# A change to a kernel

A Trainium2 kernel in raw Bass. Each change is traced through the code before it is run; then its result is given, and at the end why.

## The inputs

From the reference program:

~~~python
D_MODEL = 1024
BATCH = 1
SEQ = 256
DEPTH = 2
CHUNK = 64
D_HEAD = 64
QBLOCK = 128
ROPE_THETA = 10000.0
EPS = 1e-6
A_HEADS = 4
A_DV = 2 * D_HEAD
B_HEADS = 8
B_LOOKBACK = 8
B_BAND = (B_LOOKBACK + 1) * CHUNK
B_MAX_REL = 256
B_REL_SIZE = CHUNK + B_MAX_REL
C_HEADS = 4
C_DV = 2 * D_HEAD
N_BRANCH = 3
D_FF = 2816
A_QK = A_HEADS * 2 * D_HEAD
A_V = A_HEADS * A_DV
B_QKV = B_HEADS * D_HEAD
C_QK = C_HEADS * D_HEAD
C_V = C_HEADS * C_DV
SPLITS = (A_QK, A_QK, A_V, B_QKV, B_QKV, B_QKV, C_QK, C_QK, C_V, C_V, N_BRANCH * D_MODEL)
IN_COLS = sum(SPLITS)
DEPTH_2 = 1
GRID_W = 64
CTX_LEN = 256
D_MIX = D_MODEL
F_WIDTH = D_MIX // 4
N_FGROUPS = 4
FGROUP_DIM = F_WIDTH // N_FGROUPS
SSD_WIDTH = D_MIX - F_WIDTH
SSD_HEAD_DIM = 64
SSD_HEADS = SSD_WIDTH // SSD_HEAD_DIM
SSD_GROUPS = 4
HEADS_PER_GROUP = SSD_HEADS // SSD_GROUPS
D_STATE = 128
BC_WIDTH = SSD_GROUPS * D_STATE
CONV_DIM = SSD_WIDTH + 2 * BC_WIDTH
D_CONV = 7
CHUNK_2 = 128
XBC_OFF = F_WIDTH + SSD_WIDTH
def setup_inputs(seed=0):
    out = dict(first_inputs(seed))
    for name, value in second_inputs(seed + 1).items():
        if name != "x":
            out[name + "_2"] = value
    return out
def setup_inputs(seed=0):
    import zlib
    import numpy as np
    out = dict(_drawn_inputs(seed))
    spreads = {}
    factors = {'ffn1_norm': 3.332,
     'a_q_norm': 4.504,
     'a_k_norm': 4.52,
     'a_lambda_q1': 4.159,
     'a_subln': 4.328,
     'b_q_norm': 8.0,
     'b_k_norm': 8.0,
     'c_out_norm': 16.975,
     'ffn2_norm': 4.953,
     'b_ada_2': 13.679,
     'g_post_mix_2': 23.712,
     'g_post_ffn_2': 23.832,
     'conv_b_2': 46.529,
     'd_skip_2': 46.222,
     'g_ssd_2': 23.336,
     'a_lambda_q2': 3.685,
     'b_rel_bias': 3.731,
     'ctx_2': 8.0,
     'c_ctx_2': 7.156,
     'g_pre_mix_2': 7.481,
     'g_pre_ffn_2': 6.224,
     'a_log_2': 3.793}
    for name, (base, spread) in spreads.items():
        noise = np.random.default_rng([zlib.crc32(name.encode()), seed]).standard_normal(out[name].shape)
        drawn = base * np.exp(spread * noise) if base else spread * noise
        out[name] = __import__('jax').numpy.asarray(drawn.astype(out[name].dtype))
    for name, factor in factors.items():
        out[name] = (out[name] * factor).astype(out[name].dtype)
    return out
~~~

## The kernel

This version passes the check below. Parts that the changes do not touch are left out, as marked.

~~~python
import math
from contextlib import ExitStack
import numpy as np
import concourse.bass as bass
from concourse import mybir
F32 = mybir.dt.float32
F32R = mybir.dt.float32r
ALU = mybir.AluOpType
ACT = mybir.ActivationFunctionType
AX = mybir.AxisListType
P = 128
D = 1024
KT = D // P
S = 256
ST = S // P
DEPTH = 2
# ... lines 17 to 22 left out
SLAB = BLK * P
FFN_SLABS = 3 * FI
NGRP = 9
PROJ0 = FFN_SLABS
GATE0 = PROJ0 + 2 * NGRP
NGATE = 12
BR0 = GATE0 + NGATE
WOUT0 = BR0 + 6
FFN20 = WOUT0 + 4
LAYER_SLABS = FFN20 + FFN_SLABS
WIN20 = 0
WIN2_SLABS = 12
WOUT20 = WIN20 + WIN2_SLABS
FFN30 = WOUT20 + 4
BLOCK2_SLABS = FFN30 + FFN_SLABS
N_SLABS = DEPTH * LAYER_SLABS + BLOCK2_SLABS
NS = 5
# ... lines 40 to 47 stand in the diff
    for g in range(N_SLABS):
        order.append((False, g))
        l, pos = divmod(g, LAYER_SLABS)
# ... lines 51 to 57 stand in the diff
    return order
STREAM = weight_stream()
PLACE = {g: i for i, (is_ada, g) in enumerate(STREAM) if not is_ada}
ADA_PLACE = {a: i for i, (is_ada, a) in enumerate(STREAM) if is_ada}
SPLITS = {g: sum(1 for h in range(g + 1) if PLACE[h] % NS == PLACE[g] % NS) for g in PLACE}
def at_least(eng, sem, n):
    if n > 0:
        eng.wait_ge(sem, n)
# ... lines 66 to 69 left out
        self.eng, self.sem, self.n = eng, sem, 0
    def done(self, ins):
        self.n += 1
        ins.then_inc(self.sem, 1)
        self.eng.wait_ge(self.sem, self.n)
# ... lines 75 to 99 left out
RB = 258
def build_program(nc, t):
    ctx = ExitStack()
    base = [1280]
    def at(name, shape, dtype, offset):
        return nc.alloc_sbuf_tensor_at(name, shape, dtype, offset=offset)
    def sb(name, shape, dtype=F32):
        size = 4 * int(np.prod(shape[1:]))
        base[0] += (size + 31) // 32 * 32
        return at(name, shape, dtype, base[0] - (size + 31) // 32 * 32)
# ... lines 110 to 113 left out
    assert ring0 % 256 == 0
    raw = sb("raw", [P, NS, SLAB])
    wlo = at("wlo", [P, NS, SLAB], F32R, ring0)
    whi = sb("whi", [P, NS, SLAB], F32R)
    xT = sb("xT", [P, KT, S])
    gains_all = sb("gains_all", [P, 3 * DEPTH * KT])
    hhi0 = operand_base()
    hhi = sb("hhi", [P, KT, S], F32R)
    hlo = sb("hlo", [P, KT, S], F32R)
    ident = sb("ident", [P, P])
# ... lines 124 to 129 stand in the diff
    t_gate = at("t_gate", [P, 512], F32, f0)
# ... lines 131 to 139 left out
    rscale = sb("rscale", [P, RB])
    g0 = operand_base()
    gate_sig = sb("gate_sig", [P, 3 * KT, S])
    relbias = at("relbias", [P, BH, S], F32, g0 + 4 * 2 * KT * S)
    a0 = base[0]
    qkA = sb("qkA", [P, ST, 2, 512])
# ... lines 146 to 148 left out
    b0 = base[0]
    qkB = sb("qkB", [P, ST, 2, 512])
    y_b = at("y_b", [P, ST, 512], F32, b0)
    c0 = base[0]
    qkC = sb("qkC", [P, ST, 2, 256])
    t0 = base[0]
    tmp = sb("tmp", [P, 2, 1024])
    score0 = at("score0", [P, 8, P], F32, t0 + 4096)
    sq = at("sq", [P, KT, S], F32, t0)
    for first in (hhi0, g0, a0, c0, t0, base[0]):
        assert first % 256 == 192, first
    hid_hi, hid_lo = ([at(f"hid_{part}{b}", [P, 2, S], F32R, at_b + 2048 * j) for b, at_b in enumerate((c0, base[0]))]
                      for j, part in enumerate(("hi", "lo")))
    qkT = sb("qkT", [P, 8, S])
    sqB = at("sqB", [P, 2, 1024], F32, base[0])
    pT = sb("pT", [P, 16, P])
# ... lines 165 to 168 left out
    assert v0 % 256 == 192
    h1hi = sb("h1hi", [P, KT, S], F32R)
    h1lo = sb("h1lo", [P, KT, S], F32R)
    vA, vB, vC, gC = (at(name, [P, ST, 512], F32, hhi0 + 4096 * j) for j, name in enumerate(("vA", "vB", "vC", "gC")))
    m_hi = at("m_hi", [P, KT, S], F32R, hhi0)
    m_lo = at("m_lo", [P, KT, S], F32R, hhi0 + 8192)
    pv = sb("pv", [P, PVN])
    rope_cos = sb("rope_cos", [P, ST, HD])
    rope_sin = sb("rope_sin", [P, ST, HD])
    cosg = sb("cosg", [P, ST, 2, HD])
    sing = sb("sing", [P, ST, 2, HD])
    decay = sb("decay", [P, CH, S])
    small = sb("small", [P, 256])
    assert base[0] <= 229344, base[0]
    spare = [g0]
    def over(name, shape, dtype=F32):
        size = 4 * int(np.prod(shape[1:]))
        spare[0] += size
        return at(name, shape, dtype, spare[0] - size)
# ... lines 188 to 192 left out
    spare[0] = (spare[0] + 31) // 32 * 32
    seg = over("seg", [P, 2, 2, 3, P])
    assert spare[0] <= a0
    yw = at("yw", [P, XC, S], F32, spare[0] - 6144)
# ... lines 197 to 202 left out
    spare[0] = a0
# ... lines 204 to 212 left out
    d0 = spare[0]
# ... lines 214 to 219 left out
    hs0 = spare[0]
# ... lines 221 to 224 left out
    assert spare[0] <= 229344, spare[0]
# ... lines 226 to 231 stand in the diff
        return small2[:, sm_at[0] - n:sm_at[0]]
# ... lines 233 to 239 left out
    ps = ctx.enter_context(nc.psum_tensor("ps", [P, 8, 512], F32))
    ps_flat = ps[:, :, :].rearrange("p b n -> p (b n)")
    def sem(name):
        return ctx.enter_context(nc.semaphore(name))
# ... lines 244 to 247 left out
    const_landed = sem("const_landed")
# ... lines 249 to 260 left out
        sem(n) for n in ("gate_scaled", "gate_evac", "sig_ready", "hid_ready", "hid_hi_ready", "hid_lo_ready"))
# ... lines 262 to 265 left out
    att_free = sem("att_free")
# ... lines 267 to 277 left out
    act_step = sem("act_step")
# ... lines 279 to 285 stand in the diff
    dtT_ready, dt_tok_done = sem("dtT_ready"), sem("dt_tok_done")
# ... lines 287 to 291 left out
    sums_done, tail_exp_ready = sem("sums_done"), sem("tail_exp_ready")
# ... lines 293 to 299 left out
    NATT = 17
    TA, SA1, SA0, TB, WA, PVA, SB1, SB0, TC, WB1, PVB1, WB0, PVB0, SC, PVC, TYAB, TYC = range(NATT)
    def slab_used(eng, g):
# ... lines 303 to 308 stand in the diff
        else:
            slab_used(eng, BLOCK2_0 + WIN20 + c // 2)
# ... lines 311 to 314 left out
    def _(sp):
# ... lines 316 to 319 left out
        def load(g):
            while loaded[0] <= PLACE[g]:
# ... lines 322 to 325 left out
                sp.dma_start(raw[:, slot, :], t["w"][i]).then_inc(landed[slot], 16)
                loaded[0] += 1
        for l in range(DEPTH):
            first = l * LAYER_SLABS
            for pos in range(LAYER_SLABS):
                if pos == PROJ0 - 6:
                    at_least(sp, y_ready, 3 * l)
                    sp.dma_start(pv[:, :], t["pv"][l]).then_inc(pv_landed, 16)
                if pos == PROJ0 + 2:
                    at_least(sp, br_evac, 6 * l)
                    sp.dma_start(relbias[:, :, :], t["relbias"][l]).then_inc(bias_landed, 16)
                if l == DEPTH - 1 and pos == FFN20 + 8:
                    sp.wait_ge(m_ready, 2 * DEPTH)
                    for dst, src in ((ctxT, "ctx"), (dft_tok, "dft_tok"), (dft_chan, "dft_chan"), (tri, "tri"), (pc, "pc")):
                        sp.dma_start(dst.ap(), t[src]).then_inc(tables_landed, 16)
                load(first + pos)
        for pos in range(BLOCK2_SLABS):
            load(BLOCK2_0 + pos)
# ... lines 344 to 348 left out
    def _(pool):
        step = Steps(pool, pool_step)
        def cut_lo(g):
            slot = PLACE[g] % NS
            pool.wait_ge(hi_done[slot], SPLITS[g])
            pool.tensor_tensor(wlo[:, slot, :], raw[:, slot, :], whi[:, slot, :].bitcast(F32),
                               ALU.subtract).then_inc(lo_done[slot], 1)
        for n in range(NF3):
            for j in range(1, 4):
                pool.wait_ge(sq_ready, 4 * n + j + 1)
                ins = pool.tensor_tensor(sq[:, 0:2, :], sq[:, 0:2, :], sq[:, 2 * j:2 * j + 2, :], ALU.add)
# ... lines 360 to 366 left out
        for pos in range(WIN20 + 2, WOUT20):
            cut_lo(BLOCK2_0 + pos)
            for c in (2 * (pos - WIN20 - 3), 2 * (pos - WIN20 - 3) + 1):
# ... lines 370 to 376 left out
        for pos in range(WOUT20, FFN30 + 2):
            cut_lo(BLOCK2_0 + pos)
    @block.scalar
    def _(act):
        step = Steps(act, act_step)
        def cut_hi(g):
            if g >= N_SLABS:
                return
            slot = PLACE[g] % NS
            act.wait_ge(landed[slot], 16 * (PLACE[g] // NS + 1))
            act.activation(whi[:, slot, :], raw[:, slot, :], ACT.Copy).then_inc(hi_done[slot], 1)
# ... lines 388 to 397 left out
        def sigmoid(v):
# ... lines 399 to 404 stand in the diff
            act.activation(rsq0[:, 0:width], rsq0[:, 0:width], ACT.Exp, scale=-0.5).then_inc(rsq_ready, 1)
        def ffn(g0, f):
# ... lines 407 to 409 left out
            def hidden_hi(i):
# ... lines 411 to 413 left out
                act.activation(hid_hi[i % 2][:, :, :], t_hid[:, :], ACT.Copy).then_inc(hid_hi_ready, 1)
# ... lines 415 to 426 left out
        act.dma_start(cvec[:, :], t["cvec"]).then_inc(cvec_landed, 16)
        act.dma_start(ones[:, :], t["ones"]).then_inc(ones_landed, 16)
        for dst, src in ((ident, "ident"), (rope_cos, "rope_cos"),
                         (rope_sin, "rope_sin"), (decay, "decay")):
            act.dma_start(dst.ap(), t[src]).then_inc(const_landed, 16)
# ... lines 432 to 436 left out
        for l in range(DEPTH):
# ... lines 438 to 445 left out
            if l == 0:
                act.wait_ge(c_low, 1)
                sigmoid(csilu[:, :]).then_inc(c_sig, 1)
# ... lines 449 to 461 left out
            def group(g):
# ... lines 463 to 475 left out
            def evacuate(stage, dst, banks):
                act.wait_ge(att_full, l * NATT + stage + 1)
                act.activation(dst, ps_flat[:, 2048:2048 + banks], ACT.Copy).then_inc(att_free, 1)
# ... lines 479 to 513 left out
            group(6)
# ... lines 515 to 517 left out
            group(7)
# ... lines 519 to 521 left out
            group(8)
# ... lines 523 to 555 left out
            act.wait_ge(att_full, l * NATT + TYAB + 1)
            act.activation(yT_hi[:, 0:8, :], ps_flat[:, 2048:4096], ACT.Copy).then_inc(yT_hi_ready, 1)
# ... lines 558 to 561 left out
            gate_exp(11)
            cut_hi(m + 34)
# ... lines 564 to 569 stand in the diff
                act.wait_ge(m_ready, 2 * l + half + 1)
                act.activation(m_hi[:, 4 * half:4 * half + 4, :], merged[:, 4 * half:4 * half + 4, :],
                               ACT.Copy).then_inc(m_hi_ready, 1)
# ... lines 573 to 575 left out
            split_piece(n + 2, 0)
            split_piece(n + 2, 1)
# ... lines 578 to 583 stand in the diff
            ffn(m, 2 * l + 1)
        act.wait_ge(tables_landed, 16 * 5)
# ... lines 586 to 590 left out
        b2 = BLOCK2_0
# ... lines 592 to 594 left out
        cut_hi(b2 + WIN20 + 2)
        rsqrt2(0, 512)
        for k in range(KT):
            act.wait_ge(h32_ready, k + 2)
            act.activation(hx_hi[:, k, :], h32[:, k, :], ACT.Copy).then_inc(hx_hi_ready, 1)
# ... lines 600 to 603 left out
        for p in range(WIN2_SLABS):
            for c in (2 * p, 2 * p + 1):
                if 1 <= c <= NCONV:
                    conv_exps(c - 1)
# ... lines 608 to 614 stand in the diff
            if p == 3:
                act.wait_ge(dt_u, 1)
                act.activation(dln, dabs, ACT.Ln).then_inc(dt_ln, 1)
        act.wait_ge(sums_done, 1)
        act.activation(tail_exp, ps[:, 6, 128:224], ACT.Exp).then_inc(tail_exp_ready, 1)
        act.wait_ge(dft1_done, 1)
        act.activation(w1[:, :, :], ps_flat[:, 0:1024], ACT.Copy).then_inc(w1_ready, 1)
        act.wait_ge(z_low, 1)
        sigmoid(zex[:, :, :]).then_inc(z_sig, 1)
        for j in range(10):
            act.wait_ge(tok_done, j + 1)
            dst = xs_tok[:, :, j * P:(j + 1) * P] if j < XC else b_tok[:, :, (j - XC) * P:(j - XC + 1) * P]
            act.activation(dst, ps[:, 4 + j % 2, :].rearrange("p (t n) -> p t n", n=P), ACT.Copy).then_inc(tok_ready, 1)
        act.wait_ge(dft2_done, 1)
        act.activation(ycat[:, 0:2, :], ps[:, 2, :], ACT.Copy).then_inc(dft_ready, 1)
        act.wait_ge(states_done, 2)
        for k in range(8):
            act.wait_ge(bc_done, k + 1)
            if k >= 2:
                act.wait_ge(y_step, k - 1)
# ... lines 635 to 642 stand in the diff
        act.wait_ge(dft_ready, 1)
        act.activation(hhi[:, 0:2, :], ycat[:, 0:2, :], ACT.Copy).then_inc(ycat_hi_ready, 1)
        rsqrt2(1, S)
        for j in range(1, 4):
            act.wait_ge(y_normed, j)
            act.activation(hhi[:, 2 * j:2 * j + 2, :], ycat[:, 2 * j:2 * j + 2, :], ACT.Copy).then_inc(ycat_hi_ready, 1)
        cut_hi(b2 + WOUT20 + 4)
        cut_hi(b2 + WOUT20 + 5)
        for j in range(4):
            slab_used(act, b2 + WOUT20 + j)
            act.activation(sq[:, 2 * j:2 * j + 2, :], ps[:, 4 + j, :], ACT.Square).then_inc(sq2_ready, 1)
        rsqrt2(2, S)
        cut_hi(b2 + FFN30 + 2)
# ... lines 656 to 659 left out
        for j in range(4):
            act.wait_ge(gx_ready, j + 1)
            act.activation(hhi[:, 2 * j:2 * j + 2, :], gx[:, j % 2, :], ACT.Copy).then_inc(h_hi_ready, 1)
        cut_hi(b2 + FFN30 + 3)
        ffn(b2 + FFN30, 2 * DEPTH)
        for j in range(4):
            if j < 3:
                act.wait_ge(acc_done, 3 * 2 * DEPTH + j + 1)
            else:
                slab_used(act, b2 + FFN30 + FFN_SLABS - 1)
# ... lines 670 to 672 left out
    def _(pe):
        def weights(g):
# ... lines 675 to 689 stand in the diff
            pe.matmul(out, w_lo, hi, start=False, stop=False, skip_group_check=skip)
            return pe.matmul(out, w_hi, lo, start=False, stop=stop, skip_group_check=skip)
        def token_sums(n, token_major):
            bank = 6 if token_major else 7
# ... lines 694 to 696 left out
            for k in range(2):
                ins = pe.matmul(ps[:, bank, 0:S], ones[:, :], sq[:, k, :], start=(k == 0), stop=(k == 1))
            if token_major:
                for tt in range(ST):
                    for k in range(2):
                        ins = pe.matmul(ps[:, bank, S + tt:S + tt + 1], sq[:, k, tt * P:(tt + 1) * P],
                                        ones[:, 0:1], start=(k == 0), stop=(k == 1))
            ins.then_inc(ssum_done, 1)
        def ffn(g0, f, n, h_hi, h_lo):
            def chunk(g, bank):
                slot = weights(g)
                for c in range(2):
                    for k in range(KT):
                        ins = block3(ps[:, bank, c * S:(c + 1) * S], slot, c * KT + k, h_hi[:, k, :],
# ... lines 711 to 722 left out
            at_least(pe, gate_evac, f * FI)
            at_least(pe, hid_ready, f * FI)
            for j in range(4):
                pe.wait_ge(h_lo_ready, 4 * n + j + 1)
                for half in range(2):
                    slot = weights(g0 + half) if j == 0 else PLACE[g0 + half] % NS
                    for c in range(2):
                        for k in (2 * j, 2 * j + 1):
                            ins = block3(ps[:, 4 + half, c * S:(c + 1) * S], slot, c * KT + k, h_hi[:, k, :], h_lo[:, k, :],
# ... lines 732 to 737 stand in the diff
                if i >= 2:
                    pe.wait_ge(gate_evac, f * FI + i - 1)
                elif f in (1, 3):
                    pe.wait_ge(mods_evac, f // 2 + 1)
# ... lines 742 to 758 left out
        for l in range(DEPTH):
# ... lines 760 to 762 left out
            def group(g):
                if g >= 2:
                    pe.wait_ge(proj_evac, NGRP * l + g - 1)
                for half in range(2):
                    slot = weights(m + PROJ0 + 2 * g + half)
                    for kk in range(4):
                        k = 4 * half + kk
                        if g == 0 and kk % 2 == 0:
                            pe.wait_ge(h_lo_ready, 4 * (n + 1) + k // 2 + 1)
                        w_hi, w_lo = (w[:, slot, kk * 512:(kk + 1) * 512] for w in (whi, wlo))
# ... lines 773 to 781 left out
            def stage(k):
                at_least(pe, att_free, l * NATT + k)
            def transposes(k, tiles):
                for j, tile in enumerate(tiles):
                    ins = pe.transpose(ps_flat[:, 2048 + j * P:2048 + (j + 1) * P], tile, ident[:, :])
# ... lines 787 to 796 left out
            def gate_slab(k):
                bank = (k + 2) % 4
# ... lines 799 to 821 left out
            if l == 0:
                pe.wait_ge(const_landed, 64)
# ... lines 824 to 896 left out
            stage(TYAB)
            pe.wait_ge(y_ready, 3 * l + 2)
            transposes(TYAB, [y[:, tt, c * P:(c + 1) * P] for y in (y_a, y_b) for c in range(4) for tt in range(ST)])
            gate_slab(10)
# ... lines 901 to 912 stand in the diff
                    stage(NATT)
                if q >= 2:
                    pe.wait_ge(br_evac, 6 * l + q - 1)
                slot = weights(m + BR0 + q)
                for mm in range(4):
                    c = (q % 2) * 1024 + mm * S
                    for k in range(4):
                        kk = 4 * (q // 2) + k
                        ins = block3(ps_flat[:, c:c + S], slot, mm * 4 + k, yT_hi[:, kk, :], yT_lo[:, kk, :],
                                     start=(k == 0), stop=(k == 3))
                ins.then_inc(used[slot], 1)
            def wout(q, half):
                slot = weights(m + WOUT0 + q) if half == 0 else PLACE[m + WOUT0 + q] % NS
                pe.wait_ge(m_lo_ready, 2 * l + half + 1)
                for c in range(2):
                    for k in range(4 * half, 4 * half + 4):
                        ins = block3(ps[:, q, c * S:(c + 1) * S], slot, c * KT + k, m_hi[:, k, :],
# ... lines 930 to 944 stand in the diff
        def sums2(k, count, bank, src, waits):
            for j in range(count):
                if j % (count // len(waits)) == 0:
                    pe.wait_ge(sq2_ready, waits[j // (count // len(waits))])
                ins = pe.matmul(ps[:, bank, 0:src.shape[2]], ones[:, :], src[:, j, :],
                                start=(j == 0), stop=(j == count - 1))
            ins.then_inc(sum2_done, 1)
        pe.wait_ge(tables_landed, 16 * 5)
        pe.wait_ge(hid_ready, 2 * DEPTH * FI)
        sums2(0, KT, 3, sq2[:, :, :], [1])
        def projection(c):
            width = 512 if c <= 10 else S
            slot = weights(BLOCK2_0 + WIN20 + c // 2)
# ... lines 958 to 975 left out
        LE, GE, GT, LT = (tri[:, j, :] for j in range(4))
# ... lines 977 to 983 stand in the diff
                    ins = pe.transpose(ps[:, 5, 24 * j:24 * j + 24], dtT[0:24, j * P:(j + 1) * P], ident[0:24, 0:24])
                ins.then_inc(dt_tok_done, 1)
            if c == 10:
# ... lines 987 to 992 left out
                for q, terms in enumerate(sums):
                    for j, (lhs, rhs) in enumerate(terms):
                        ins = pe.matmul(ps[:, 6, 128 + 12 * q:140 + 12 * q], lhs, rhs, start=(j == 0),
                                        stop=(j == len(terms) - 1))
                ins.then_inc(sums_done, 1)
        pe.wait_ge(uz_evac, 8)
        for tt in range(ST):
            for ch in range(2):
                ins = pe.matmul(ps[:, tt, ch * S:(ch + 1) * S], ycat[:, ch, tt * P:(tt + 1) * P], dft_chan[:, :, :],
                                start=True, stop=True)
        ins.then_inc(dft1_done, 1)
        for j in range(10):
# ... lines 1005 to 1008 left out
            for q in range(4):
                ins = pe.transpose(ps[:, 4 + j % 2, q * P:(q + 1) * P], src[:, q * P:(q + 1) * P], ident[:, :])
# ... lines 1011 to 1017 left out
                                    start=(tt == 0 and part == 0), stop=(tt == 1 and part == 1))
# ... lines 1019 to 1024 stand in the diff
                tok = slice(tt * P, (tt + 1) * P)
                ins = pe.matmul(ps[:, 6 + tt, g * P:(g + 1) * P], b_t[:, g, tok], c_t[:, g, tok], start=True, stop=True)
        ins.then_inc(cb_done, 1)
        def state(d, g, tiles):
            bank, col = tiles[0] + 2 * d + g // 2, (g % 2) * S
            pairs = tiles[1]
            for j, (lhs, rhs) in enumerate(pairs):
                ins = pe.matmul(ps[:, bank, col:col + 192], lhs[:, g * P:(g + 1) * P], rhs[:, g * 192:(g + 1) * 192],
# ... lines 1033 to 1046 left out
        ins.then_inc(states_done, 1)
        def decay_sums(k):
# ... lines 1049 to 1054 stand in the diff
                ins = pe.matmul(ps[:, 6 + d, 0:3 * P], ones[:, :], rows, start=True, stop=True)
            ins.then_inc(bc_done, 1)
        pe.wait_ge(h1_ready, 1)
        decay_sums(0)
# ... lines 1059 to 1064 stand in the diff
            for j in range(3):
# ... lines 1066 to 1068 left out
                for d in range(2):
                    carried = hstate[:, d, (tt if d == 0 else 1 - tt), cols]
# ... lines 1071 to 1076 stand in the diff
            for c in range(2):
# ... lines 1078 to 1086 left out
        ffn(BLOCK2_0 + FFN30, 2 * DEPTH, NF3, hhi, hlo)
        sums2(4, KT, 6, sq[:, :, :], [13, 14, 15, 16])
    @block.vector
    def _(dve):
        step = Steps(dve, dve_step)
        done = step.done
        def tt_(out, a, b, op):
            return dve.tensor_tensor(out, a, b, op)
        def newton(v, r0, s, out):
            done(tt_(s, r0, r0, ALU.mult))
            done(tt_(s, s, v, ALU.mult))
            done(dve.tensor_scalar(s, s, -0.5, 1.5, ALU.mult, ALU.add))
            return tt_(out, r0, s, ALU.mult)
        def cut_lo(g):
# ... lines 1101 to 1104 left out
            tt_(wlo[:, slot, :], raw[:, slot, :], whi[:, slot, :].bitcast(F32), ALU.subtract).then_inc(lo_done[slot], 1)
        def token_scale(n, width):
            bank = 6 if width == RB else 7
            dve.wait_ge(ssum_done, n + 1)
            dve.tensor_scalar(var[:, 0:width], ps[:, bank, 0:width], 1.0 / D, EPS, ALU.mult, ALU.add)\
               .then_inc(var_ready, 1)
# ... lines 1111 to 1120 stand in the diff
                ins = dve.scalar_tensor_tensor(h1lo[:, k, :], xT[:, k, :], gains_all[:, n * KT + k:n * KT + k + 1],
                                               h1hi[:, k, :].bitcast(F32), ALU.mult, ALU.subtract)
# ... lines 1123 to 1132 left out
        def add_ffn(g0, f):
            def update(j):
# ... lines 1135 to 1139 left out
                dve.scalar_tensor_tensor(x2, ps[:, j, :], 0.5, x2, ALU.mult, ALU.add).then_inc(x_ready, 1)
            return update
        def ffn(g0, f):
            r2b = rscale[:, 0:S].unsqueeze(1).to_broadcast([P, 2, S])
            pair = "p (a b) -> p a b"
            def gate(i):
                bank = 4 + 2 * (i % 2)
                slab_used(dve, g0 + 3 * i - 1 if i else g0)
                tt_(t_gate[:, :].rearrange(pair, a=2), ps[:, bank, :].rearrange(pair, a=2), r2b, ALU.mult)\
# ... lines 1149 to 1152 left out
            def up(i):
                bank = 5 + 2 * (i % 2)
# ... lines 1155 to 1157 left out
                tt_(t_hid[:, :], ps[:, bank, :], t_up[:, :], ALU.mult).then_inc(hid_ready, 1)
# ... lines 1159 to 1179 left out
        dve.tensor_scalar(csilu[:, :], cvec[:, :], LOWEST, None, ALU.max).then_inc(c_low, 1)
# ... lines 1181 to 1184 left out
        for l in range(DEPTH):
# ... lines 1186 to 1190 left out
            cut_lo(m + 3)
# ... lines 1192 to 1198 stand in the diff
            cut_lo(m + 2)
# ... lines 1200 to 1204 left out
            dve.wait_ge(const_landed, 64)
# ... lines 1206 to 1210 left out
            dve.tensor_reduce(lam_v, prod, AX.X, ALU.add).then_inc(lam_ready, 1)
# ... lines 1212 to 1222 left out
            done(tt_(lam, lam, lam_init, ALU.add))
            def small_rsqrt(k, width, scale):
                dve.wait_ge(step.sem, step.n)
                dve.tensor_scalar(small[:, 0:width], small[:, 0:width], scale, EPS, ALU.mult, ALU.add)\
# ... lines 1227 to 1230 left out
            def head_norm(k, qk, squares):
# ... lines 1232 to 1234 left out
                done(dve.tensor_reduce(small[:, 0:32], squares[:, :, :].rearrange("p a (h d) -> p (a h) d", d=HD), AX.X, ALU.add))
                small_rsqrt(k, 32, 1.0 / HD)
                done(tt_(heads, heads, small[:, 96:128].unsqueeze(2).to_broadcast([P, 32, HD]), ALU.mult))
            def rope(qk, tt, heads, cos, sin):
# ... lines 1239 to 1249 left out
                return tt_(x4, a4, b4, ALU.add)
# ... lines 1251 to 1270 left out
            def score_max(k, stage, score, keys, bias):
                dve.wait_ge(att_full, l * NATT + stage + 1)
# ... lines 1273 to 1277 left out
                ins.then_inc(att_free, 1)
                dve.wait_ge(att_free, l * NATT + stage + 1)
# ... lines 1280 to 1331 left out
            dve.wait_ge(att_free, l * NATT + PVA + 1)
# ... lines 1333 to 1341 left out
            def b_out(stage, tt, r):
                dve.wait_ge(att_full, l * NATT + stage + 1)
                split_h = "p (j c d) -> p j c d"
                inv = small[:, r:r + 8].rearrange("p (c j) -> p j c", c=2).unsqueeze(3).to_broadcast([P, 4, 2, HD])
                tt_(y_b[:, tt, :].rearrange(split_h, j=4, c=2), ps[:, 4, :].rearrange(split_h, j=4, c=2),
                    inv, ALU.mult).then_inc(att_free, 1)
# ... lines 1348 to 1363 left out
            dve.wait_ge(att_full, l * NATT + SC + 1)
# ... lines 1365 to 1370 left out
            ins.then_inc(att_free, 1)
# ... lines 1372 to 1374 left out
            dve.wait_ge(att_free, l * NATT + PVC + 1)
# ... lines 1376 to 1381 left out
            def transposed_lo(j, a, b):
                dve.wait_ge(yT_hi_ready, 2 * l + j + 1)
                tt_(yT_lo[:, a:b, :].rearrange("p a b -> p (a b)"), ps_flat[:, 2048:2048 + (b - a) * S],
                    yT_hi[:, a:b, :].rearrange("p a b -> p (a b)").bitcast(F32), ALU.subtract)\
                    .then_inc(att_free, 1)
# ... lines 1387 to 1393 left out
            for q in range(6):
                branch, half = q // 2, q % 2
                slab_used(dve, m + BR0 - PROJ0 + q)
# ... lines 1397 to 1401 left out
                else:
                    tt_(g, part, g, ALU.mult).then_inc(br_evac, 1)
                    dve.wait_ge(br_evac, 6 * l + q + 1)
                    ins = tt_(mg, mg, g, ALU.add)
# ... lines 1406 to 1420 left out
            wout0 = l * LAYER_SLABS + WOUT0
            def add_mixer(j):
                slab_used(dve, wout0 + j)
                x2 = xT[:, 2 * j:2 * j + 2, :].rearrange("p a b -> p (a b)")
                tt_(x2, x2, ps[:, j, :], ALU.add).then_inc(x_ready, 1)
# ... lines 1426 to 1434 left out
            add_mixer(3)
# ... lines 1436 to 1443 stand in the diff
            update(j)
# ... lines 1445 to 1447 left out
        def norm2_start(k, bank, width, channels):
            dve.wait_ge(sum2_done, k + 1)
            dve.tensor_scalar(var2[:, 0:width], ps[:, bank, 0:width], 1.0 / channels, EPS, ALU.mult, ALU.add)\
# ... lines 1451 to 1454 left out
        def norm2(k, bank, width, channels):
            norm2_start(k, bank, width, channels)
            norm2_end(k, width)
        def normalise(first, last):
            for k in range(first, last):
                for v, src in enumerate((xT, ctxT)):
                    ins = tt_(h32[:, k, v * S:(v + 1) * S], src[:, k, :], r2[:, v * S:(v + 1) * S], ALU.mult)
            done(ins)
# ... lines 1463 to 1471 stand in the diff
        done(dve.tensor_scalar(amix, mods[:, KT:2 * KT, :], 1.0, None, ALU.add))
        done(tt_(amix, amix, vec2("g_pre_mix").unsqueeze(2).to_broadcast([P, KT, 2]), ALU.mult))
        for k in range(KT):
            for v in range(2):
                h = h32[:, k, v * S:(v + 1) * S]
                ins = dve.tensor_scalar(h, h, amix[:, k, v:v + 1], mods[:, k, v:v + 1], ALU.mult, ALU.add)
# ... lines 1478 to 1482 left out
        def conv(j):
# ... lines 1484 to 1489 left out
            done(dve.tensor_scalar(dst[:, 0:width], src[:, 0:width], conv_w[:, j, half:half + 1], conv_b[:, j:j + 1],
                                   ALU.mult, ALU.add))
            x_src, x_dst = (v[:, 0:S].rearrange("p (r n) -> p r n", n=ROW) for v in (src, dst))
            for d in (-3, -2, -1, 1, 2, 3):
# ... lines 1494 to 1496 left out
                ins = dve.scalar_tensor_tensor(to, x_src[:, :, lo + d:ROW + hi + d], w, to, ALU.mult, ALU.add)
                if width == 512:
                    to = dst[:, S + lo:512 + hi]
                    ins = dve.scalar_tensor_tensor(to, src[:, S + lo + d:512 + hi + d], w, to, ALU.mult, ALU.add)
# ... lines 1501 to 1507 left out
        for j in range(NCONV):
            conv(j)
            if j == 2:
                dve.wait_ge(dt_tok_done, 1)
                done(tt_(dv.rearrange("p (t n) -> p t n", n=24), ps[:, 5, 0:96].rearrange("p (t n) -> p t n", n=24),
                         vec2("dt_bias").unsqueeze(1).to_broadcast([P, 4, 24]), ALU.add))
                dve.scalar_tensor_tensor(dabs, dv, -1.0, dv, ALU.mult, ALU.max).then_inc(dt_abs, 1)
            if j == 4:
                dve.wait_ge(dt_exp, 1)
                dve.tensor_scalar(dabs, du, 1.0, None, ALU.add).then_inc(dt_u, 1)
            if j == 6:
                dve.wait_ge(dt_ln, 1)
                done(dve.tensor_scalar(dabs, dabs, -1.0, None, ALU.add))
                done(dve.tensor_scalar(dt_, dabs, 0.0, None, ALU.is_equal))
                tt_(dabs, dabs, dt_, ALU.add)
                done(tt_(dln, dln, dt_, ALU.add))
# ... lines 1524 to 1526 left out
                done(dve.scalar_tensor_tensor(dt_, dv, 0.0, dln, ALU.max, ALU.add))
                dve.wait_ge(a_exp, 1)
# ... lines 1529 to 1535 stand in the diff
        done(tt_(ycat[:, 2:, :], ycat[:, 2:, :], zex[:, :, :], ALU.mult))
        dve.wait_ge(sums_done, 1)
        dve.wait_ge(tail_exp_ready, 1)
# ... lines 1539 to 1561 left out
        def state_of(bank):
            return ps[:, bank:bank + 2, :].rearrange("p b (g n) -> p (b g) n", n=S)[:, :, 0:192]
# ... lines 1564 to 1572 left out
        for d in range(2):
            ins = tt_(by_group(hstate[:, d, 1, :]), by_group(hstate[:, d, 1, :]), state_of(4 + 2 * d), ALU.add)
# ... lines 1575 to 1604 left out
        for j in range(XC // 2):
            for m in (2 * j, 2 * j + 1):
                ins = dve.scalar_tensor_tensor(yw[:, m, :], xs_t[:, m, 0:S], vec2("d_skip")[:, m:m + 1],
                                               ps_flat[:, m * S:(m + 1) * S], ALU.mult, ALU.add)
            done(ins)
            y2 = ycat[:, 2 * j + 2:2 * j + 4, :]
# ... lines 1611 to 1617 stand in the diff
        done(tt_(gffn, mods[:, 5 * KT:6 * KT, 0], vec2("g_post_ffn"), ALU.mult))
        norm2_end(1, S)
# ... lines 1620 to 1632 left out
        def gated_add(banks, gate, signal):
            for j in range(4):
# ... lines 1635 to 1639 left out
                tt_(x2, x2, gated[:, 2 * j:2 * j + 2, :], ALU.add).then_inc(signal, 1)
# ... lines 1641 to 1649 left out
        for j in range(4):
# ... lines 1651 to 1656 left out
            for c in range(2):
                k = 2 * j + c
                g_ = gx[:, j % 2, c * S:(c + 1) * S]
                ins = dve.tensor_scalar(g_, g_, affn[:, k:k + 1], mods[:, 3 * KT + k, 0:1], ALU.mult, ALU.add)
# ... lines 1661 to 1664 left out
        cut_lo(BLOCK2_0 + FFN30 + 2)
        cut_lo(BLOCK2_0 + FFN30 + 3)
        ffn(BLOCK2_0 + FFN30, 2 * DEPTH)
# ... lines 1668 to 1670 left out
def slab_blocks(w, chunks_first=True):
    k, m = w.shape[0] // P, w.shape[1] // P
    b = w.reshape(k, P, m, P)
    order = (1, 2, 0, 3) if chunks_first else (1, 0, 2, 3)
    return b.transpose(order).reshape(P, k * m // BLK, SLAB).transpose(1, 0, 2)
def ffn_stream(gate, up, down):
    g, u = slab_blocks(gate), slab_blocks(up)
    d = slab_blocks(down, chunks_first=False)
# ... lines 1679 to 1683 left out
def wide_slabs(w):
    return list(w.reshape(2, 4, P, 512).transpose(0, 2, 1, 3).reshape(2, P, SLAB))
def cols_on_partitions(v):
    return v.reshape(-1, P).T
def layer_stream(a, l):
# ... lines 1689 to 1691 left out
    for name in ("aq", "ak", "bq", "bk", "av", "cqk", "bv", "cv", "cg"):
        out += wide_slabs(w[:, start[name]:start[name] + 512])
    out += list(slab_blocks(w[:, 4608:]))
    for name in ("w_branch_a", "w_branch_b", "w_branch_c"):
        out += list(slab_blocks(a[name][l]))
    out += list(slab_blocks(a["w_out"][l]))
    out += ffn_stream(a["ffn2_w_gate"][l], a["ffn2_w_up"][l], a["ffn2_w_down"][l])
    assert len(out) == LAYER_SLABS
    return out
def block2_stream(a):
# ... lines 1702 to 1705 left out
    out = list(slab_blocks(cols))
    out += list(slab_blocks(a["w_out_2"][0]))
    out += ffn_stream(a["w_gate_2"][0], a["w_up_2"][0], a["w_down_2"][0])
    assert len(out) == BLOCK2_SLABS
    return out
def lay_out(a):
    f = np.float32
    out = {"x": a["x"][0].T.reshape(KT, P, S).transpose(1, 0, 2)}
    slabs = []
# ... lines 1715 to 1721 stand in the diff
    swap = np.r_[HD // 2:HD, 0:HD // 2]
    rows = []
    for l in range(DEPTH):
# ... lines 1725 to 1730 left out
    out["pv"] = np.broadcast_to(np.stack(rows)[:, None, :], (DEPTH, P, PVN))
# ... lines 1732 to 1749 left out
    row, col = np.arange(P)[:, None], np.arange(P)[None, :]
    out["tri"] = np.stack([row <= col, row >= col, row > col, row < col], axis=1).astype(f)
    rep = lambda v: np.broadcast_to(v.reshape(1, -1), (P, v.size))
    out["cvec"] = np.stack([cols_on_partitions(a["c_2"][0]), cols_on_partitions(a["c_ctx_2"])], axis=2).reshape(P, -1)
# ... lines 1754 to 1759 left out
    out["ident"] = np.eye(P, dtype=f)
# ... lines 1761 to 1775 left out
~~~

## The check

Each version is built for the chip and then run in the instruction-level simulator with its race detector on. The run must end, and the outputs must be finite and agree with the reference within bounds. A version can fail by a data race, a semaphore race, a deadlock, NaN or inf, wrong values, a read of memory that it has not written, or a refusal by the build. The simulator fills memory that was never written with NaN and refuses most reads of bytes that still belong to an earlier tile. The race detector takes semaphore waits and drains, with what follows from them, as order. Queue order serves between TensorE's matmuls and transposes, except in the row-tile case below; on another engine it does not order a compute instruction's write after an earlier compute instruction's read, whatever the distance. It also counts as data races, when nothing orders them, two engines on one PSUM bank and 32-partition quadrant, reads included; two matmuls from different row tiles of one tiling mode into one bank and quadrant; and two Pool instructions in which different Q7 cores both read or both write the same 16 partitions, the cores being counted from each operand's start partition. A wait on an engine's compute instruction covers its earlier compute instructions. Most reads of SBUF or PSUM bytes last written under another tensor's name are refused, padding included.

## Change 1, to the kernel above

~~~diff
--- before.py
+++ after.py
@@ -40,8 +40,9 @@
 BLOCK2_0 = DEPTH * LAYER_SLABS
 NF3 = 3 * DEPTH
 N_ADA = 24
-ADA_LAYER = 6
-ADA_AT = (GATE0 + 11, GATE0 + 11, BR0 + 2, BR0 + 5, WOUT0 + 1, WOUT0 + 2)
+ADA_LAYER = 4
+ADA_AT = (GATE0 + 11, BR0 + 2, BR0 + 5, WOUT0 + 2)
+ADA_AT2 = tuple(range(WIN2_SLABS)) + 4 * (WIN2_SLABS - 1,)
 def weight_stream():
     order = []
     ada = 0
@@ -51,7 +52,7 @@
         if l < DEPTH:
             count = ADA_AT.count(pos)
         else:
-            count = int(g - BLOCK2_0 < WIN2_SLABS)
+            count = ADA_AT2.count(g - BLOCK2_0)
         order += [(True, ada + i) for i in range(count)]
         ada += count
     assert ada == N_ADA
@@ -124,6 +125,8 @@
     ones = sb("ones", [P, P])
     cvec = sb("cvec", [P, 2 * KT])
     csilu = sb("csilu", [P, 2 * KT])
+    c_pad = sb("c_pad", [P, KT, 32])
+    sel = sb("sel", [P, 2])
     mods_raw = sb("mods_raw", [P, 2 * N_ADA, 2])
     f0 = base[0]
     base[0] += 8192
@@ -226,6 +229,9 @@
     hx_hi = at("hx_hi", [P, KT, 512], F32R, hhi0)
     xs_tok = at("xs_tok", [P, 4, 768], F32, hhi0)
     w1 = at("w1", [P, ST, 512], F32, hhi0 + 12288)
+    ada_rows = [at(f"ada_rows{j}", [P, 2, 512], F32, first)
+                for j, first in enumerate((b0 + 4096, spare[0]))]
+    assert spare[0] + 4096 <= 229344
     sm_at = [0]
     def part2(n):
         sm_at[0] += n
@@ -279,7 +285,7 @@
     tables_landed = sem("tables_landed")
     c_low, c_sig, c_ready = sem("c_low"), sem("c_sig"), sem("c_ready")
     z_low, z_sig = sem("z_low"), sem("z_sig")
-    mods_evac = sem("mods_evac")
+    mods_evac, mods_summed, rows_evac = sem("mods_evac"), sem("mods_summed"), sem("rows_evac")
     sq2_ready, sum2_done, var2_ready, rsq2_ready = (sem(n) for n in ("sq2_ready", "sum2_done", "var2_ready", "rsq2_ready"))
     h32_ready, hx_hi_ready, hx_lo_ready = sem("h32_ready"), sem("hx_hi_ready"), sem("hx_lo_ready")
     proj2_done = sem("proj2_done")
@@ -303,6 +309,8 @@
         eng.wait_ge(used[PLACE[g] % NS], PLACE[g] // NS + 1)
     def ada_used(eng, a):
         eng.wait_ge(used[ADA_PLACE[a] % NS], ADA_PLACE[a] // NS + 1)
+    def ada_row(group):
+        return ada_rows[int(group >= 2 * DEPTH)][:, group % 2, :]
     def wait_chunk(eng, c):
         if c % 2 == 0 and c < 22:
             eng.wait_ge(proj2_done, c // 2 + 1)
@@ -399,6 +407,11 @@
             step.done(act.activation(v, v, ACT.Exp, scale=-1.0))
             step.done(act.activation(v, v, ACT.Ln, bias=1.0))
             return act.activation(v, v, ACT.Exp, scale=-1.0)
+        def ada_evacuate(group, bank):
+            ada_used(act, 2 * group + 1)
+            if group >= 2:
+                act.wait_ge(mods_summed, group - 1)
+            act.activation(ada_row(group), ps[:, bank, :], ACT.Copy).then_inc(rows_evac, 1)
         def token_rsqrt(n, width):
             act.wait_ge(var_ready, n + 1)
             step.done(act.activation(rsq0[:, 0:width], var[:, 0:width], ACT.Ln))
@@ -564,6 +577,7 @@
             cut_hi(m + 35)
             act.wait_ge(att_full, l * NATT + TYC + 1)
             act.activation(yT_hi[:, 8:12, :], ps_flat[:, 2048:3072], ACT.Copy).then_inc(yT_hi_ready, 1)
+            ada_evacuate(2 * l, 6)
             cut_hi(m + 36)
             cut_hi(m + 37)
             for half in range(2):
@@ -578,6 +592,7 @@
             cut_hi(m + 1)
             split_piece(n + 2, 2)
             split_piece(n + 2, 3)
+            ada_evacuate(2 * l + 1, 7)
             cut_hi(m + 2)
             cut_hi(m + 3)
             token_rsqrt(n + 2, S)
@@ -608,7 +623,10 @@
                 elif 15 <= c < 23:
                     wait_chunk(act, c)
                     act.activation(ycat[:, c - 15, :], ps[:, c % 4, 0:S], ACT.Copy).then_inc(uz_evac, 1)
-            cut_hi(b2 + WIN20 + p + 3)
+            if 3 <= p + 2 < WIN2_SLABS:
+                cut_hi(b2 + WIN20 + p + 2)
+            if p % 2 == 1:
+                ada_evacuate(2 * DEPTH + p // 2, 7)
             if p == 2:
                 act.wait_ge(dt_abs, 1)
                 act.activation(du, dabs, ACT.Exp, scale=-1.0).then_inc(dt_exp, 1)
@@ -635,8 +653,10 @@
             for bank, dst, signal in ((6, ce, ce_exp), (4, seg, seg_exp)):
                 act.activation(dst[:, k % 2, :, :, :].rearrange("p d h n -> p d (h n)"), ps[:, bank:bank + 2, 0:384],
                                ACT.Exp).then_inc(signal, 1)
-            if k == 0:
-                cut_hi(b2 + WOUT20 + 3)
+            if k in (3, 7):
+                ada_evacuate(10 + k // 4, 3)
+            if k % 2 == 1:
+                cut_hi(b2 + WOUT20 + k // 2)
         for j in range(XC // 2):
             act.wait_ge(y_gated, j + 1)
             act.activation(yw[:, 2 * j:2 * j + 2, :], ycat[:, 2 * j + 2:2 * j + 4, :], ACT.Square).then_inc(sq2_ready, 1)
@@ -675,15 +695,23 @@
             slot = PLACE[g] % NS
             pe.wait_ge(lo_done[slot], SPLITS[g])
             return slot
-        def ada(a, bank, col):
+        def ada(a, bank):
             slot = ADA_PLACE[a] % NS
             pe.wait_ge(landed[slot], 16 * (ADA_PLACE[a] // NS + 1))
-            for c in range(2):
-                for k in range(KT):
-                    b = c * KT + k
-                    ins = pe.matmul(ps[:, bank, col + 2 * c:col + 2 * c + 2], raw[:, slot, b * P:(b + 1) * P],
-                                    csilu[:, 2 * k:2 * k + 2], start=(k == 0), stop=(k == KT - 1))
+            if a % 2 == 0:
+                at_least(pe, rows_evac, a // 2)
+            for kk in range(4):
+                k = 4 * (a % 2) + kk
+                ins = pe.matmul(ps[32 * kk:32 * kk + 32, bank, :], c_pad[:, k, :], raw[:, slot, kk * 512:(kk + 1) * 512],
+                                start=(a % 2 == 0), stop=(a % 2 == 1), tile_position=(0, 32 * kk))
             ins.then_inc(used[slot], 1)
+        def ada_sum(group, bank, col):
+            pe.wait_ge(rows_evac, group + 1)
+            row = ada_row(group)
+            for j in range(4):
+                ins = pe.matmul(ps[:, bank, col + 2 * j:col + 2 * j + 2], row[:, j * P:(j + 1) * P], sel[:, :],
+                                start=True, stop=True)
+            ins.then_inc(mods_summed, 1)
         def block3(out, slot, b, hi, lo, start, stop, skip=False):
             w_hi, w_lo = (w[:, slot, b * P:(b + 1) * P] for w in (whi, wlo))
             pe.matmul(out, w_hi, hi, start=start, stop=False, skip_group_check=skip)
@@ -732,6 +760,10 @@
                                          start=(c == 0 and k == 0), stop=(k == KT - 1), skip=True)
                     if j == 3:
                         ins.then_inc(used[slot], 1)
+            if f in (1, 3):
+                pe.wait_ge(rows_evac, f + 1)
+                ada_sum(f - 1, 7, S)
+                ada_sum(f, 7, S + 8)
             if n < NF3:
                 token_sums(n, False)
             for i in range(1, FI):
@@ -901,12 +933,12 @@
             gate_slab(11)
             stage(TYC)
             pe.wait_ge(c_ready, 1)
-            ada(ADA_LAYER * l, 6, 0)
-            ada(ADA_LAYER * l + 1, 6, 4)
+            pe.wait_ge(att_free, l * NATT + TYAB + 1)
+            ada(ADA_LAYER * l, 6)
             pe.wait_ge(gsig_scaled, NGATE * l + NGATE)
             for q in range(6):
                 if q == 3:
-                    ada(ADA_LAYER * l + 2, 6, 8)
+                    ada(ADA_LAYER * l + 1, 6)
                     pe.wait_ge(y_ready, 3 * l + 3)
                     transposes(TYC, [y_c[:, tt, c * P:(c + 1) * P] for c in range(4) for tt in range(ST)])
                 if q == 4:
@@ -930,15 +962,14 @@
                                      m_lo[:, k, :], start=(c == 0 and k == 0), stop=(k == KT - 1), skip=True)
                 if half == 1:
                     ins.then_inc(used[slot], 1)
-            ada(ADA_LAYER * l + 3, 6, 12)
+            ada(ADA_LAYER * l + 2, 7)
             wout(0, 0)
             wout(1, 0)
             wout(0, 1)
             wout(1, 1)
-            ada(ADA_LAYER * l + 4, 6, 16)
             wout(2, 0)
             wout(2, 1)
-            ada(ADA_LAYER * l + 5, 6, 20)
+            ada(ADA_LAYER * l + 3, 7)
             wout(3, 0)
             wout(3, 1)
             ffn(m + FFN20, 2 * l + 1, n + 2, h1hi, h1lo)
@@ -977,7 +1008,10 @@
         for c in range(23):
             projection(c)
             if c % 2 == 1 or c == 22:
-                ada(2 * ADA_LAYER + c // 2, 7, 4 * (c // 2))
+                p = c // 2
+                if p >= 2 and p % 2 == 0:
+                    ada_sum(2 * DEPTH + p // 2 - 1, 6, S + 8 * (p // 2 - 1))
+                ada(DEPTH * ADA_LAYER + p, 7)
             if c == 2:
                 pe.wait_ge(dtT_ready, 1)
                 for j in range(4):
@@ -1019,6 +1053,7 @@
         ins.then_inc(dft2_done, 1)
         pe.wait_ge(conv_silu, NCONV)
         pe.wait_ge(tail_exp_ready, 1)
+        ada_sum(9, 6, S + 8 * 5)
         pe.wait_ge(mods_evac, DEPTH + 1)
         for tt in range(ST):
             for g in range(NG):
@@ -1049,6 +1084,8 @@
             pe.wait_ge(rows_ready, k + 1)
             if k >= 1:
                 pe.wait_ge(seg_exp, k)
+            if k == 6:
+                ada_sum(10, 4, 3 * P)
             for d, between in enumerate((GT, LT)):
                 rows = dA_rows[:, k % 2, d, :, :]
                 pe.matmul(ps[:, 4 + d, 0:3 * P], between, rows, start=True, stop=True)
@@ -1059,6 +1096,8 @@
         pe.wait_ge(xdt_ready, 1)
         for k in range(8):
             tt, g = k // NG, k % NG
+            if k % 2 == 0:
+                ada(20 + k // 2, 3)
             if k < 7:
                 decay_sums(k + 1)
             pe.wait_ge(factors_ready, k + 1)
@@ -1071,6 +1110,7 @@
                     pe.matmul(out, carried, ce[:, k % 2, d, j, :], start=(d == 0), stop=False)
                     ins = pe.matmul(out, xdt[:, tt, d, cols], seg[:, k % 2, d, j, :], start=False, stop=(d == 1))
             ins.then_inc(y_step, 1)
+        ada_sum(11, 4, 3 * P + 8)
         sums2(1, XC, 3, yw[:, :, :], [2, 3, 4])
         for q in range(4):
             slot = weights(BLOCK2_0 + WOUT20 + q)
@@ -1111,10 +1151,10 @@
             dve.wait_ge(rsq_ready, n + 1)
             newton(var[:, 0:width], rsq0[:, 0:width], rsq1[:, 0:width], rscale[:, 0:width]).then_inc(r_ready, 1)
             dve.wait_ge(r_ready, n + 1)
-        def mods_out(first, slabs, bank):
-            ada_used(dve, first // 2 + slabs - 1)
-            dve.tensor_copy(mods_raw[:, first:first + 2 * slabs, :],
-                            ps[:, bank, 0:4 * slabs].rearrange("p (m v) -> p m v", v=2)).then_inc(mods_evac, 1)
+        def mods_out(group, count, bank, col):
+            dve.wait_ge(mods_summed, group + count)
+            dve.tensor_copy(mods_raw[:, 4 * group:4 * (group + count), :],
+                            ps[:, bank, col:col + 8 * count].rearrange("p (m v) -> p m v", v=2)).then_inc(mods_evac, 1)
         def low(n, j):
             dve.wait_ge(h_hi_ready, 4 * n + j + 1)
             for k in (2 * j, 2 * j + 1):
@@ -1192,7 +1232,13 @@
             token_scale(n, S)
             if l == 0:
                 dve.wait_ge(c_sig, 1)
-                tt_(csilu[:, :], csilu[:, :], cvec[:, :], ALU.mult).then_inc(c_ready, 1)
+                done(dve.memset(c_pad[:, :, :], 0.0))
+                tt_(c_pad[:, :, 0:2], csilu[:, :].rearrange("p (k v) -> p k v", v=2),
+                    cvec[:, :].rearrange("p (k v) -> p k v", v=2), ALU.mult)
+                dve.wait_ge(const_landed, 64)
+                done(tt_(sel[:, :], ident[:, 0:2], ident[:, 32:34], ALU.add))
+                done(tt_(sel[:, :], sel[:, :], ident[:, 64:66], ALU.add))
+                tt_(sel[:, :], sel[:, :], ident[:, 96:98], ALU.add).then_inc(c_ready, 1)
             ffn(m, 2 * l)
             split(n + 1, add_ffn(m, 2 * l))
             m += PROJ0
@@ -1436,8 +1482,8 @@
             low(n + 2, 3)
             cut_lo(m + 2)
             cut_lo(m + 3)
-            mods_out(2 * ADA_LAYER * l, ADA_LAYER, 6)
             token_scale(n + 2, S)
+            mods_out(2 * l, 2, 7, S)
             ffn(m, 2 * l + 1)
         update = add_ffn(DEPTH * LAYER_SLABS - FFN_SLABS, 2 * DEPTH - 1)
         for j in range(4):
@@ -1463,9 +1509,9 @@
         b_ada = vec2("b_ada").unsqueeze(2).to_broadcast([P, 6 * KT, 2])
         def modulation(first, last):
             m = slice(first, last)
-            dve.wait_ge(mods_evac, DEPTH + int(last > 3 * KT))
+            dve.wait_ge(mods_evac, DEPTH + (2 if last > 2 * KT else 0))
             done(tt_(mods[:, m, :], mods_raw[:, m, :], b_ada[:, m, :], ALU.add))
-        modulation(0, 3 * KT)
+        modulation(0, 2 * KT)
         norm2_start(0, 3, 512, D)
         norm2_end(0, 512)
         normalise(0, 8)
@@ -1529,7 +1575,7 @@
                 dve.scalar_tensor_tensor(dA.rearrange("p (t n) -> p t n", n=24), dt_.rearrange("p (t n) -> p t n", n=24),
                                          -1.0, aexp.unsqueeze(1).to_broadcast([P, 4, 24]), ALU.mult, ALU.mult)\
                    .then_inc(dA_ready, 1)
-        mods_out(4 * ADA_LAYER, 2 * ADA_LAYER, 7)
+        mods_out(2 * DEPTH, 6, 6, S)
         dve.wait_ge(uz_evac, 8)
         dve.tensor_scalar(zex[:, :, :], ycat[:, 2:, :], LOWEST, None, ALU.max).then_inc(z_low, 1)
         dve.wait_ge(z_sig, 1)
@@ -1611,7 +1657,8 @@
             tt_(y2, y2, yw[:, 2 * j:2 * j + 2, :], ALU.mult).then_inc(y_gated, 1)
         dve.wait_ge(y_gated, XC // 2)
         norm2_start(1, 3, S, 768)
-        modulation(3 * KT, 6 * KT)
+        mods_out(10, 2, 4, 3 * P)
+        modulation(2 * KT, 6 * KT)
         done(dve.tensor_scalar(affn, mods[:, 4 * KT:5 * KT, 0], 1.0, None, ALU.add))
         tt_(affn, affn, vec2("g_pre_ffn"), ALU.mult)
         tt_(gmix, mods[:, 2 * KT:3 * KT, 0], vec2("g_post_mix"), ALU.mult)
@@ -1715,7 +1762,7 @@
     for l in range(DEPTH):
         slabs += layer_stream(a, l)
     slabs += block2_stream(a)
-    ada = slab_blocks(a["w_ada_2"][0])
+    ada = sum((wide_slabs(a["w_ada_2"][0][:, 512 * g:512 * (g + 1)]) for g in range(N_ADA // 2)), [])
     out["w"] = np.stack([ada[i] if is_ada else slabs[i] for is_ada, i in STREAM])
     out["gains"] = np.concatenate([cols_on_partitions(a[name][l]) for l in range(DEPTH)
                                    for name in ("ffn1_norm", "mix_norm", "ffn2_norm")], axis=1)
~~~

### Trace

1. Hunks in order.
- `ADA_LAYER` 6→4, new `ADA_AT`, `ADA_AT2`: stream order and ring places.
- New SBUF `c_pad` [P,8,32], `sel` [P,2], `ada_rows[0]` at b0+4096, `ada_rows[1]` at `spare[0]`.
- New semaphores `mods_summed`, `rows_evac`; helper `ada_row`.
- ACT: `ada_evacuate`, called in each layer (banks 6, 7), in the projection loop (bank 7) and at k=3,7 (bank 3); `cut_hi` moved.
- PE: `ada` writes four 32-partition strips of a whole bank; `ada_sum` sums strips with `sel` into bank 7, 6 or 4.
- DVE: `mods_out` waits on `mods_summed`; builds `c_pad`, `sel`; `modulation` split at 2*KT; two block-2 `mods_out` calls.
- Host: ada weights through `wide_slabs`.

2. Does the stream agree with PE order? Layer: `ADA_AT` has 4 entries, twice gives 8. `ADA_AT2` is 0..11 plus four of 11, 16 entries; the total is 24 = N_ADA. PE runs ada 4l after gate slab 11, 4l+1 after q=2, 4l+2 after q=5, 4l+3 after wout(2): positions GATE0+11, BR0+2, BR0+5, WOUT0+2. Block 2 runs ada 8+p after slab p, then 20..23 at k=0,2,4,6 before WOUT20. The orders match.

3. Arithmetic. `wide_slabs` gives half a%2 as [P,4,512], so block kk is k = 4*(a%2)+kk. Strip kk sums k=kk and k=4+kk; the start flag clears bank × quadrant, and each strip is its own quadrant. `sel` is 1 where p mod 32 equals v, so `row.T @ sel` adds four strips. `c_pad[:, :, 0:2]` takes `csilu` in (k v) order, as `cvec` was stacked. The memset is closed by `done`, and PE's `c_ready` wait covers the earlier DVE writes. Values are right.

4. Is the PE operand form legal? lhsT is [128,32], rhs [128,512] fp32, output 512 fp32 in one bank at start partition 32kk, `tile_position=(0, 32*kk)`. The Trainium skill's tensor engine page ties the column tile to the output's start partition at 0/32/64/96. That holds. All four use row tile 0, so the rule on different row tiles is not touched.

5. Layer banks. ada(4l, 6): TYAB transposes filled banks 4-7; the added `att_free >= l*NATT+16` follows both readers, since DVE frees after `yT_hi_ready`. Between ada 4l and 4l+1, PE writes branch banks 0-3 only; TYC's 2048:3072 is banks 4,5. ACT's `ada_evacuate(2l, 6)` waits for `ada_used(4l+1)`. ada(4l+2, 7) waits `rows_evac >= 2l+1`, satisfied by that evacuation. In `ffn`, `ada_sum` writes bank 7 columns 256..271, then `token_sums` writes 0..255. DVE waits `ssum_done` in `token_scale` before `mods_out(2l, 2, 7, S)`, and PE waits `mods_evac` before i=1 uses bank 7. Ordered.

6. `ada_rows[0]`: it lies on the second half of `qkB`, beyond `y_b` (4096 bytes). Tables land at pos FFN20+8; by then `load(FFN20+7)` has waited for slab FFN20+2, used at i=1, after both `ada_sum`s. That covers the reads. Group 2 over group 0 waits `mods_summed >= 1`. The tenants around `spare[0]` are in left-out lines.

7. Block 2 counts of `mods_summed`. The layers give 4. In the projection loop `p >= 2 and p % 2 == 0` fires at c=5, 9, 13, 17, 21 (p=2,4,6,8,10), groups 4,5,6,7,8. At c=22 p is 11, odd. So the count after the loop is 9. The tenth increment is `ada_sum(9, 6, S + 8 * 5)`, placed on PE after `dft2_done`, `pe.wait_ge(conv_silu, NCONV)` and `pe.wait_ge(tail_exp_ready, 1)`.

8. Who waits for ten? DVE, after the conv loop: `mods_out(2 * DEPTH, 6, 6, S)` does `dve.wait_ge(mods_summed, group + count)` = 4+6 = 10. Behind it in the DVE queue stand `uz_evac`, then `...then_inc(z_low, 1)`. So `z_low` cannot come before `ada_sum(9)`.

9. Does PE reach `ada_sum(9)` without `z_low`? ACT's queue after the projection loop is: tail_exp (needs `sums_done`), w1 copy (`dft1_done`), `act.wait_ge(z_low, 1)`, sigmoid, then the ten token copies reading `ps[:, 4 + j % 2, :]` and raising `tok_ready`. ACT performs w1 and stops at `z_low`; no `tok_ready` is raised.

10. PE after dft1 enters `for j in range(10)`, transposing into bank `4 + j % 2`. At j=0 and 1 banks 4 and 5 are fresh. At j=2 bank 4 is rewritten while ACT's copy for j=0 has not run. The wait itself is in lines 1005 to 1008, left out. But the starting version passes the race detector, and the sole printed reader of that bank is the ACT copy behind `z_low`; its completion must be ordered before the j=2 write. Any such order makes PE depend on ACT having passed `z_low`.

11. The cycle: DVE `mods_out` waits for `ada_sum(9)`; `ada_sum(9)` is behind PE's token transposes; those need ACT's token copies; ACT waits for `z_low`; `z_low` is behind `mods_out` on DVE. Could another increment give the tenth? `ada_sum(10)` and `(11)` come later still on PE. Before the change `mods_out` waited only on `used` of the last ada slab, raised at c=22, ahead of the token loop, so no such edge existed.

12. Does anything break before? Bank 6: ACT's tail_exp read comes after `ada_evacuate(9, 7)`, which waits for `ada_used(19)`, after `ada_sum(8)`; the next PE write there waits `tail_exp_ready`. Bank 7: every even ada waits for the previous `rows_evac`. ACT at p=1 waits for ada 9, which needs slab 1 only; `cut_hi` runs up to slab 3 by then. At p=9 it cuts slab 11. No earlier stall is seen.

13. Later places, briefly: group 10 rows come from bank 3 at k=3, and `ada_sum(10, 4, 3*P)` goes to columns 384..391, outside the 0:384 read by the exponentials, after `seg_exp`. `modulation` waits `mods_evac` 4 after the second `mods_out`. None of this is reached.

14. Weighing: the ring of waits in step 11 holds on every schedule, because each queue is in order. The unseen lines could avoid it only by leaving the bank 4/5 reuse unordered, which the passing version rules out. Remaining doubt is the build's view of the column-tiled fp32 matmul and the address of `ada_rows[1]`. The forecast is a hang in block 2, with DVE at `mods_summed >= 10`, ACT at `z_low` and PE in the token transposes.

Verdict before the run: it deadlocks (chance of passing: 4 in 100).

### Result

The version deadlocked.

~~~text
DeadlockException: Deadlock detected!
simulate(): machine quiescent with 34 timeline(s) still parked — deadlock:
  core 0 I-13678: parked on SemWait { wait: SyncWait { sync_type: semaphore, id: 213, ant_name: Some("tok_ready"), wait_mode: sem_ge_imm, wait_value: Some(1), wait_reg: None }, receive_overhead_ns: 29 }
  core 0 I-17985: parked on SemWait { wait: SyncWait { sync_type: semaphore, id: 183, ant_name: Some("mods_summed"), wait_mode: sem_ge_imm, wait_value: Some(10), wait_reg: None }, receive_overhead_ns: 7 }
  core 0 I-2378: parked on SemWait { wait: SyncWait { sync_type: semaphore, id: 180, ant_name: Some("z_low"), wait_mode: sem_ge_imm, wait_value: Some(1), wait_reg: None }, receive_overhead_ns: 8 }
[cut]
~~~

## Trying a fix

Step 11 found this ring. The message shows its three waits: `mods_summed` at 10 (I-17985, the count of `mods_out(2 * DEPTH, 6, 6, S)`), `z_low` at 1 (I-2378) and `tok_ready` at 1 (I-13678); the rest is cut. `ada_sum(9)` must precede the token loop.

~~~diff
--- before.py
+++ after.py
@@ -1031,4 +1031,6 @@
                 ins.then_inc(sums_done, 1)
         pe.wait_ge(uz_evac, 8)
+        pe.wait_ge(tail_exp_ready, 1)
+        ada_sum(9, 6, S + 8 * 5)
         for tt in range(ST):
             for ch in range(2):
@@ -1053,6 +1055,4 @@
         ins.then_inc(dft2_done, 1)
         pe.wait_ge(conv_silu, NCONV)
-        pe.wait_ge(tail_exp_ready, 1)
-        ada_sum(9, 6, S + 8 * 5)
         pe.wait_ge(mods_evac, DEPTH + 1)
         for tt in range(ST):
~~~

`ada_sum(9)` now needs only `rows_evac` 10 and `tail_exp_ready`, both raised by ACT before its `z_low` wait, so DVE gets its tenth count. The moved wait still orders ACT's bank 6 read before the PE write and DVE's read. The remaining risk is the part never reached: bank 3 after the state sums, bank 4 before the output slabs, and the ring places of ada 20 to 23. Their printed counts agree, but some guards are left out. Chance of passing: 82 in 100.

The patched version passed the check.

The run confirms that the ring was the fault and that nothing behind it fails the check; the patched version was not run on a chip. The patch cures the fault. It gives up the DFT's start ahead of `tail_exp_ready`. "must precede the token loop" is too strong: by the printed lines, `mods_out` could instead follow `dve.wait_ge(tail_exp_ready, 1)` on DVE; that order was not run, and the waits of PE's token loop are left out. "needs only" omits `pe.wait_ge(uz_evac, 8)`, which ACT also satisfies before `z_low`.

## Why change 1 failed

The rule comes from the code: each engine stops at its own wait, so an increment queued behind that ring never happens. Before the change, `mods_out` waited through `ada_used` for the last ada slab, consumed at c = 22, before the transposes. A chip would hang too: the Trainium skill's page on debugging hangs gives unsatisfiable semaphore waits as a usual cause. Not run on a chip.

The trace in hindsight. The verdict was right. Steps 7 to 11 decided it, and they hold. Step 10 rested on left-out lines, inferring the bank 4 wait from the race check; the parked `tok_ready` >= 1 fits that inference at j = 2. Step 6 left the neighbours of `ada_rows[1]` open, and step 14 left the build's view of the column-tiled fp32 matmul open. The failing run built and reached block 2, so the build accepts it; the patched version keeps both, so the check finds no fault in either. No second fault showed.

To carry over. When a consumer's wait moves from an early increment to a new one, count the increments raised before it, and check that the last one is not queued behind work that needs something the waiting engine issues later.
